# A change to a kernel

A Trainium2 kernel in Tile. Each change is traced through the code before it is run; then its result is given, and at the end why.

## The inputs

From the reference program:

~~~python
D_MODEL = 2048
BATCH = 1
SEQ = 128
DEPTH = 2
DEC_BATCH = 1
DEC_SEQ = 128
PAST_LEN = 128
GRID_W = 64
CHUNK = 128
QBLOCK = 128
A_WIDTH = 1024
A_GROUPS = 8
A_GDIM = A_WIDTH // A_GROUPS
NA_HEADS = 16
NA_HEAD_DIM = 64
NA_WIDTH = NA_HEADS * NA_HEAD_DIM
NA_KH_MAX = 8
NA_KW = 16
D_FF = 4 * D_MODEL
ROPE_THETA = 10000.0
EPS = 1e-6
N_MOD = 6
IN_COLS = 2 * A_WIDTH + 3 * NA_WIDTH + 2 * D_MODEL
SPLITS = [int(s) for s in np.cumsum([A_WIDTH, A_WIDTH, NA_WIDTH, NA_WIDTH, NA_WIDTH, D_MODEL])]
kernel_name = 'hybrid_gmlp_natten_prefix_diffusion_step'
_first_inputs = setup_inputs
_narrow_inputs = setup_inputs
~~~

The reference program's inputs, by name, type and shape:

~~~text
x_prompt: float32 [1, 128, 2048]
x_sample: float32 [1, 128, 2048]
cache_ctx_k: float32 [1, 2, 16, 128, 64]
cache_ctx_v: float32 [1, 2, 16, 128, 64]
c: float32 [1, 2048]
c_ctx: float32 [2048]
w_mod: float32 [2, 2048, 12288]
b_mod: float32 [2, 12288]
g_pre_mix: float32 [2, 2048]
g_post_mix: float32 [2, 2048]
g_pre_ffn: float32 [2, 2048]
g_post_ffn: float32 [2, 2048]
w_in: float32 [2, 2048, 9216]
sgu_ln_g: float32 [2, 1024]
sgu_ln_b: float32 [2, 1024]
sgu_w: float32 [2, 8, 128, 128]
sgu_b: float32 [2, 8, 128]
na_rpb: float32 [2, 16, 15, 31]
w_pa: float32 [2, 1024, 2048]
w_pb: float32 [2, 1024, 2048]
w_out: float32 [2, 2048, 2048]
w_ff1: float32 [2, 2048, 8192]
w_ff2: float32 [2, 8192, 2048]
~~~

## The kernel

This version passes the check below. Parts that the changes do not touch are left out, as marked.

~~~python
import numpy as np
import concourse.bass as bass
import concourse.tile as tile
from concourse import mybir
from concourse.masks import make_identity
F32 = mybir.dt.float32
BF16 = mybir.dt.bfloat16
F32R = mybir.dt.float32r
U8 = mybir.dt.uint8
AF = mybir.ActivationFunctionType
OP = mybir.AluOpType
AX = mybir.AxisListType
D = 2048
T = 256
DEPTH = 2
EPS = 1e-6
NEG = -3.0e38
RAW_BUFS = 6
MOD_BUFS = 4
SPLIT_BUFS = 4
HELD = 10
RAW_HELD = 3
BUFS = 42
S2_BUFS = 6
LEAD = 7
START_MODS = [2, 2, 2, 2, 4, 4, 0]
MOD_QUADS = []
for _l in range(DEPTH):
    for _ms in ((1, 0), (2,), (4, 3), (5,)):
        MOD_QUADS += [(_l, _m, _q) for _q in range(4) for _m in _ms]
BG_LIMIT = 5.0
MOD_LIMIT = [2.0, 2.0, 2.0, 2.0]
START_SPLIT = 3
FINE_MODS = [0, 4, 4, 0, 0, 0, 0]
ENDS = [20, 33, 44, 48]
PE_QUADS = set(range(11)) | {12, 14, 16, 18, 38, 42}
FIN_LAG = 4
MOD_AGE = 4
START_BUFS = 6
PACE = [0.6, 0.92, 0.92, 0.92]
S_START = 60
S_STEP = 4
MOD_ON_PE = [n in PE_QUADS for n in range(48)]
LAST = [11, 4, 11, 4]
CHAIN_AT = (0, 1, 3, 4, 6, 7, 9, 11, 12)
AHEAD = [0] * 9 + [1, 2, 3, 4, 5, 6] + [6] * 6 + [7, 8, 9]
SWAP16 = [i ^ 16 for i in range(32)]
class Job:
    __slots__ = ("src", "raw", "group", "kh", "parts", "mod", "fine", "after")
    def __init__(self, src, group=None, kh=0, mod=None, fine=False):
        self.src, self.group, self.kh, self.mod, self.fine = src, group, kh, mod, fine
        self.raw = self.parts = None
        self.after = 0
class Group:
    __slots__ = ("n", "tok", "rhs", "post", "ps", "part", "acc")
    def __init__(self, n, rhs, post, tok=False):
        self.n, self.rhs, self.post, self.tok = n, rhs, post, tok
        self.ps = self.acc = None
        self.part = False
def _metered(load, key, fn, fixed, per_k):
    def call(out, *a, **k):
        n = 1
        for d in out.shape[1:]:
            n *= d
        load[key] += fixed + per_k * n / 1000.0
        return fn(out, *a, **k)
    return call
class _Meter:
    def __init__(self, load, eng):
        self.load, self.eng = load, eng
    def __getattr__(self, name):
        fast = name in ("tensor_scalar", "tensor_copy")
        return _metered(self.load, "dve", getattr(self.eng, name), 0.08, 0.55 if fast else 1.05)
def body(tc, io):
    nc = tc.nc
    pools = [
        tc.tile_pool(name="const", bufs=1),
        tc.tile_pool(name="u4", bufs=BUFS),
        tc.tile_pool(name="s2", bufs=S2_BUFS),
        tc.tile_pool(name="tiny", bufs=16),
        tc.tile_pool(name="psm", bufs=2, space=bass.MemoryType.PSUM),
        tc.tile_pool(name="psa", bufs=4, space=bass.MemoryType.PSUM),
        tc.tile_pool(name="psd", bufs=1, space=bass.MemoryType.DRAM),
# ... lines 84 to 87 left out
    def u4(dt=F32, name="u4"):
        return u4p.tile([128, 1024], dt, tag="u4", name=name)
    def s2(dt=F32):
        return s2p.tile([128, 512], dt, tag="s2", name="s2")
    def tiny(n):
        return tinyp.tile([128, 16], F32, tag="tiny", name="tiny")[:, :n]
    def aux():
        return psa.tile([128, 512], F32, tag="aux", name="aux")
    def v4(t, n=4):
        return t.rearrange("p (b t) -> p b t", b=n)
    def f(t):
        return t.bitcast(F32)
    load = dict(dve=0.0, act=0.0)
    act = _metered(load, "act", nc.scalar.activation, 0.2, 0.83)
    dve = _Meter(load, nc.vector)
    tt = dve.tensor_tensor
    X = {}
    def load_x(src):
        for c in range(4):
            X[c] = v4(u4())
            nc.sync.dma_start(X[c], src[:, 4 * c:4 * c + 4, :])
    cT = cst.tile([128, 16, 2], F32, name="cT")
    nc.sync.dma_start(cT, io["cT"])
    bmod = cst.tile([128, DEPTH, 6, 16], F32, name="bmod")
    gv = cst.tile([128, DEPTH, 4, 16], F32, name="gv")
    nc.sync.dma_start(bmod, io["bmod"])
    nc.sync.dma_start(gv, io["gv"])
    ropec = cst.tile([128, 2, 128], F32, name="ropec")
    cmask = cst.tile([128, 128], U8, name="cmask")
    csw = cst.tile([128, 16, 32], F32, name="csw")
    dve.memset(csw, 0.0)
    act(csw[:, :, 0:2], cT, AF.Silu)
    sbc = cst.tile([128, 2, D], F32, name="sbc")
    c2 = sbc[:, 0, :32]
    nc.sync.dma_start(c2, io["c2"].rearrange("g (p f) -> (g p) f", f=32))
    act(c2, c2, AF.Silu)
    ident = cst.tile([128, 128], F32, name="ident")
    make_identity(nc, ident)
    ones = cst.tile([128, 128], F32, name="ones")
    dve.memset(ones, 1.0)
    epsb = cst.tile([128, 1], F32, name="epsb")
    dve.memset(epsb, EPS)
    neg = cst.tile([128, 1], F32, name="neg")
    dve.memset(neg, NEG)
    sd = psd.tile([2, D], F32, name="sd")
    mv = cst.tile([128, DEPTH, 6, 16, 2], F32, name="mv")
    junk = cst.tile([128, 1024], BF16, name="junk")
    dump = cst.tile([128, 512], BF16, name="dump")
    gd = psd.tile([DEPTH, 2, 2, D], F32, name="gd")
    ready = set()
    def mat(l, m, kt, g):
        assert (l, m, kt) in ready
        return mv[:, l, m, kt, g:g + 1]
    def derive(l, m, k0, nk):
        ready.update((l, m, k) for k in range(k0, k0 + nk))
        d = mv[:, l, m, k0:k0 + nk, :]
        if m in (1, 4):
            g = gv[:, l, 0 if m == 1 else 2, k0:k0 + nk]
            dve.scalar_tensor_tensor(d, d, 1.0, g[:, :, None].to_broadcast([128, nk, 2]), op0=OP.add, op1=OP.mult)
        elif m in (2, 5):
            g = gv[:, l, 1 if m == 2 else 3, k0:k0 + nk]
            tt(d, d, g[:, :, None].to_broadcast([128, nk, 2]), op=OP.mult)
    def mod_dot(job):
        l, m, q, k = job.mod
        if k == 0:
# ... lines 153 to 164 left out
    bg, bgm = [], []
    def pump(queue):
        if queue:
            try:
                next(queue[0])
            except StopIteration:
                queue.pop(0)
    def drain(queue):
        while queue:
            pump(queue)
    def mod_fin(l, m, k0, nb, accs_ps):
        accs = s2()[:, :128 * nb]
        act(accs, accs_ps[:, :128 * nb], AF.Copy)
        for _ in range(FIN_LAG):
# ... lines 179 to 187 left out
        tt(d, d, bm, op=OP.add)
        derive(l, m, k0, nb)
    def mod_mm(job):
        l, m, q, k = job.mod
        nk, k0, nb = (4, 4 * (k % 4), 2) if job.fine else (2, 2 * k, 4)
# ... lines 193 to 202 left out
    def mod_jobs(n):
        l, m, q = MOD_QUADS[n]
        return [Job(io["wm"][8 * n + k], mod=(l, m, q, k), fine=n < 2) for k in range(8)]
    def quad():
        return v4(u4(F32R)), v4(u4(F32R))
    def rms_cols(src):
        r = tiny(src.shape[1])
        act(r, src, AF.Sqrt, bias=epsb, scale=1.0 / D)
        dve.reciprocal(r, r)
        return r
    def spread(r):
        o = aux()
        for g in range(2):
            nc.tensor.transpose(o[:, 128 * g:128 * g + 128], r[:, g:g + 1].to_broadcast([128, 128]), ident)
        return o
    def fold(acc, sq, first):
        s = v4(sq)
        tt(s[:, 0:2, :], s[:, 0:2, :], s[:, 2:4, :], op=OP.add)
        if first:
            tt(acc, s[:, 0, :], s[:, 1, :], op=OP.add)
        else:
            tt(s[:, 0, :], s[:, 0, :], s[:, 1, :], op=OP.add)
            tt(acc, acc, s[:, 0, :], op=OP.add)
    def h_part(todo, tiles, r2, l, ma, mb, c, steps, flush):
        def finish():
            t, s = todo.pop(0)
            tt(low[:, s, :], t[:, s, :], f(high[:, s, :]), op=OP.subtract)
        t, (high, low) = tiles
        for b0, n in steps:
            s = slice(b0, b0 + n)
            if r2 is not None:
                tt(t[:, s, :], X[c][:, s, :], r2[:, None, :T].to_broadcast([128, n, T]), op=OP.mult)
            for b in range(b0, b0 + n):
                for g in range(2):
                    w = t[:, b, 128 * g:128 * g + 128]
                    sc, sh = mat(l, ma, 4 * c + b, g), mat(l, mb, 4 * c + b, g)
                    if g == 0 or n == 1:
                        dve.tensor_scalar(w, w, sc, sh, op0=OP.mult, op1=OP.add)
                    else:
                        act(w, w, AF.Identity, scale=sc, bias=sh)
            act(high[:, s, :], t[:, s, :], AF.Copy)
            todo.append((t, s))
            if len(todo) > 1:
                finish()
        while flush and todo:
            finish()
    def split(job):
        wh, wl = v4(u4(F32R, "wh"), 2), v4(u4(F32R, "wl"), 2)
        r = v4(job.raw, 2)
        act(wh, r, AF.Copy)
        tt(wl, r, f(wh), op=OP.subtract)
        job.parts = (wh, wl)
    def mm_half(job, gs=(0, 1)):
        G = job.group
        if G.ps is None:
            G.ps = psm.tile([128, 1024], F32, tag="mm", name="mm")
        wh, wl = job.parts
        n = (2 if job.kh < 2 else 4) if G.part else 2 * G.n
        for j in range(2):
            kt = 2 * job.kh + j
            hl = [h[:, kt % 4, :] for h in G.rhs[kt // 4]]
            first, last = kt % n == 0, kt % n == n - 1
            if G.tok:
                for g in gs:
                    o = G.ps[:, 512 * g:512 * g + 512]
                    hh, lo = (h[:, 128 * g:128 * g + 128] for h in hl)
                    nc.tensor.matmul(o, hh, wh[:, j, :], start=first, stop=False)
                    nc.tensor.matmul(o, hh, wl[:, j, :], start=False, stop=False)
                    nc.tensor.matmul(o, lo, wh[:, j, :], start=False, stop=last)
            else:
                hh, lo = hl
                for b in range(4):
                    o = G.ps[:, T * b:T * b + T]
                    s = slice(128 * b, 128 * b + 128)
                    kw = dict(skip_group_check=True)
                    nc.tensor.matmul(o, wh[:, j, s], hh, start=first and b % 2 == 0, stop=False, **kw)
                    nc.tensor.matmul(o, wh[:, j, s], lo, start=False, stop=False, **kw)
                    nc.tensor.matmul(o, wl[:, j, s], hh, start=False, stop=last, **kw)
    def gtiles(src, G):
        return [Job(src[k], G, k) for k in range(G.n)]
    def mixing(l, hs):
        S = {}
        st = S.setdefault
        pre, seq = [], []
        def open_layer():
            S["wsT"] = u4()
            nc.sync.dma_start(S["wsT"], io["wsT"][l])
            for n in ("lng", "lnb", "bs"):
                t = u4()
                nc.sync.dma_start(t, io[n][l:l + 1, :].to_broadcast([128, 1024]))
                S[n] = t
        def post_av(a):
            def post(ps, gs):
                if a == 0 and gs[0] == 0:
                    S["av"] = [u4(), u4()]
                for g in gs:
                    act(S["av"][g][:, 512 * a:512 * a + 512], ps[:, 512 * g:512 * g + 512], AF.Gelu_apprx_tanh)
            return post
        def post_au(a):
            def post(ps):
                t = u4()
                act(t, ps, AF.Gelu_apprx_tanh)
                st("u", []).append(t)
                if a == 0:
                    open_layer()
                else:
                    bg.append(sgu())
            return post
        def sgu():
# ... lines 312 to 322 left out
                dve.scalar_tensor_tensor(ag[:, 2:3], ag[:, 0:1], -1.0, ag[:, 3:4], op0=OP.mult, op1=OP.mult)
                yield
                act(a, a, AF.Identity, scale=ag[:, 3:4], bias=ag[:, 2:3])
                yield
                tt(a, a, S["lng"], op=OP.mult)
                yield
                tt(a, a, S["lnb"], op=OP.add)
                yield
            del S["lng"], S["lnb"]
            ws = v4(S["wsT"], 8)
            bs = v4(S["bs"], 8)
            ya = [quad() for _ in range(2)]
            for k in range(4):
                o = aux()
                for j in range(2):
                    for g in range(2):
                        gi = 2 * k + j
                        nc.tensor.matmul(o[:, T * j + 128 * g:T * j + 128 * g + 128],
                                         S["av"][g][:, 128 * gi:128 * gi + 128], ws[:, gi, :], start=True, stop=True)
                yield
                t = s2()
# ... lines 344 to 348 left out
                yield
                hi, lo = (h[:, 2 * (k % 2):2 * (k % 2) + 2, :] for h in ya[k // 2])
                act(hi, t, AF.Copy)
                yield
                tt(lo, t, f(hi), op=OP.subtract)
            for n in ("av", "u", "wsT", "bs"):
                del S[n]
            S["yav"] += ya
        S["yav"], S["ybv"], S["mg"] = [], [], 0
        def rope(ap):
            sh = v4(s2())
            dve.stream_shuffle(sh, ap, SWAP16)
            tt(ap, ap, ropec[:, 0:1, :].to_broadcast([128, 4, 128]), op=OP.mult)
            yield
            tt(sh, sh, ropec[:, 1:2, :].to_broadcast([128, 4, 128]), op=OP.mult)
            tt(ap, ap, sh, op=OP.add)
        def post_q(a):
            def post(ps):
                t = u4()
                act(t, ps, AF.Copy, scale=0.125)
                st("q", []).append(v4(t))
                bg.append(rope(v4(t)[:, :, 128:]))
            return post
        def post_k(a):
            def post(ps):
                p = v4(ps)
                if a == 0:
                    S["kp"] = u4()
                t = v4(u4())
                nc.sync.dma_start(t[:, :, 128:], io["ckT"][l][:, 4 * a:4 * a + 4, :])
                act(t[:, :, :128], p[:, :, 128:], AF.Copy)
                act(v4(S["kp"], 8)[:, 4 * a:4 * a + 4, :], p[:, :, :128], AF.Copy)
                st("kx", []).append(t)
                bg.append(rope(t[:, :, :128]))
                if a == 1:
                    nc.sync.dma_start(io["state_k"][l], S["kp"])
            return post
        def post_v(a):
            def post(ps, gs):
                if a == 0:
                    S["v"] = [u4(), u4()]
                    load_bias(0)
                    S["cv"] = u4()
                    nc.sync.dma_start(S["cv"], io["cv"][l])
                for g in range(2):
                    act(S["v"][g][:, 512 * a:512 * a + 512], ps[:, 512 * g:512 * g + 512], AF.Copy)
                if a == 1:
                    nc.sync.dma_start(io["state_v"][l], S["v"][0])
                    bg.append(attention())
            return post
        def load_bias(t):
            b = s2()
            nc.sync.dma_start(b, io["bias"][l, t])
            S["bias", t] = b
        def attention():
            yb = [quad() for _ in range(2)]
            for t in range(4):
# ... lines 406 to 417 left out
                P = u4()
                p4 = v4(P)
                for s, e in ((0, 0), (1, 1), (1, 0), (0, 1)):
# ... lines 421 to 423 left out
                    else:
                        act(p4[:, 2 * s:2 * s + 2, 128:], o[:, :, 128:], AF.Copy)
                if t < 3:
                    load_bias(t + 1)
                mx, sm = tiny(4), tiny(4)
                dve.tensor_reduce(mx, p4, axis=AX.X, op=OP.max, negate=True)
                yield
                for i in range(4):
                    act(p4[:, i, :], p4[:, i, :], AF.Exp, bias=mx[:, i:i + 1], scale=1.0, accum_out=sm[:, i:i + 1])
                yield
                dve.reciprocal(sm, sm)
                yield
                for i in range(4):
                    act(p4[:, i, :], p4[:, i, :], AF.Copy, scale=sm[:, i:i + 1])
                yield
                pw, pc = aux(), aux()
                for i in range(4):
                    nc.tensor.transpose(pw[:, 128 * i:128 * i + 128], p4[:, i, :128], ident)
                for i in range(4):
                    nc.tensor.transpose(pc[:, 128 * i:128 * i + 128], p4[:, i, 128:], ident)
                tw, tcx = s2(), s2()
                act(tw, pw, AF.Copy)
                act(tcx, pc, AF.Copy)
                yield
                yield
                o = aux()
                for b in range(2):
                    for e, (w, p) in enumerate(((S["v"][1], tw), (S["cv"], tcx))):
                        for s in range(2):
                            h, i = 2 * (2 * t + b) + s, 2 * s + b
                            nc.tensor.matmul(o[64 * s:64 * s + 64, 128 * b:128 * b + 128], w[:, 64 * h:64 * h + 64],
                                             p[:, 128 * i:128 * i + 128], start=e == 0, stop=e == 1)
                hi, lo = (h[:, 2 * (t % 2):2 * (t % 2) + 2, 128:] for h in yb[t // 2])
                act(hi, v4(o)[:, 0:2, :], AF.Copy)
                yield
                tt(lo, v4(o)[:, 0:2, :], f(hi), op=OP.subtract)
            for t in range(2):
                sc = [aux(), aux()]
                kp = v4(S["kp"], 8)
                for b in range(4):
# ... lines 464 to 468 left out
                P = u4()
# ... lines 470 to 508 left out
        def until(key):
            def go():
                while not S[key]:
                    pump(bg)
            return go
        def post_gate(key):
            def post(ps, gs):
                t = u4()
                act(t, ps, AF.Tanh, scale=0.5)
                S[key] = t
            return post
        def post_pa(j):
            def post(ps, gs):
                t = S.pop("sg")
                dve.scalar_tensor_tensor(t, t, 1.0, ps, op0=OP.add, op1=OP.mult)
                m[j] = t
            return post
        def post_pb(j):
            def post(ps, gs):
                t = S.pop("sg")
                dve.scalar_tensor_tensor(t, t, 1.0, ps, op0=OP.add, op1=OP.mult)
                bg.append(merge(t, m.pop(j)))
            return post
        def merge(t, ma):
            tt(t, t, ma, op=OP.add)
            yield
            yield
            for e in range(2):
                o = aux()
                for b in range(2):
                    for g in range(2):
                        c = 512 * g + 256 * e + 128 * b
                        nc.tensor.transpose(o[:, T * b + 128 * g:T * b + 128 * g + 128], t[:, c:c + 128], ident)
                if e == 0:
                    mg.append(quad())
                    out = mg[-1]
                hi, lo = (h[:, 2 * e:2 * e + 2, :] for h in out)
                act(hi, v4(o, 2), AF.Copy, scale=0.5)
                yield
                yield
                dve.scalar_tensor_tensor(lo, v4(o, 2), 0.5, f(hi), op0=OP.mult, op1=OP.subtract)
                S["mg"] += 1
        def merged(n):
            def go():
                while S["mg"] < n:
                    pump(bg)
            return go
        Y = new_out(l, 2)
        def post_out(o):
            def post(ps, gs):
                if o == 0:
                    load_rows(io["x"] if l == 0 else xd)
                out_stats(Y, ps, o, gs)
            return post
# ... lines 563 to 593 left out
    def new_out(l, m):
        return {"l": l, "m": m, "st": [tiny(4) for _ in range(2)]}
    def load_rows(src):
        for o in range(4):
            X[o] = v4(u4(), 2)
            nc.sync.dma_start(X[o], src[:, o])
    def load_gate(Y):
        def go():
            l, m = Y["l"], Y["m"]
            o = aux()
            nc.tensor.transpose(o[:32, :128], mv[:, l, m].rearrange("p k g -> p (k g)"), ident)
            t = s2()[:32, :128]
            act(t, o[:32, :128], AF.Copy)
            d = gd[l, m // 3]
            nc.sync.dma_start(d.rearrange("g (k p) -> k g p", p=128), t)
            Y["y"] = []
            for k in range(4):
                y = v4(u4(), 2)
                Y["y"].append(y)
                for g in range(2):
                    nc.sync.dma_start(y[:, g, :], d[g:g + 1, 512 * k:512 * k + 512].to_broadcast([128, 512]))
        return go
    def out_stats(Y, src, o, gs):
        src = v4(src, 2)
        for g in gs:
            act(dump, src[:, g, :], AF.Square, accum_out=Y["st"][g][:, o:o + 1])
        for g in gs[::-1]:
            y = Y["y"][o][:, g, :]
            tt(y, src[:, g, :], y, op=OP.mult)
    def ffn(l, hs):
        seq = []
        Y = new_out(l, 5)
        acc = []
        def post_ff1(hid):
            def post(ps):
                t = u4()
                act(t, ps, AF.Relu)
                act(t, t, AF.Square)
                hid.append(quad())
                hi, lo = hid[-1]
                act(hi, v4(t), AF.Copy)
                tt(lo, v4(t), f(hi), op=OP.subtract)
            return post
        def post_ff1_rows(hid):
            def turn(t, g):
                yield
                o = aux()
                for b in range(4):
                    nc.tensor.transpose(o[:, 128 * b:128 * b + 128], t[:, 128 * b:128 * b + 128], ident)
                hi, lo = (h[:, :, 128 * g:128 * g + 128] for h in hid[0])
                act(hi, v4(o), AF.Copy)
                yield
                tt(lo, v4(o), f(hi), op=OP.subtract)
            def post(ps, gs):
                for g in gs:
                    if g == 0:
                        hid.append(quad())
                    t = s2()
                    act(t, ps[:, 512 * g:512 * g + 512], AF.Relu)
                    act(t, t, AF.Square)
                    bg.append(turn(t, g))
            return post
        def post_ff2(c, o):
            def post(ps, gs):
                if c == 0:
                    acc.append(u4())
                    act(acc[o], ps, AF.Copy)
                elif c < 3:
                    tt(acc[o], acc[o], ps, op=OP.add)
                else:
                    for g in gs:
                        w = slice(512 * g, 512 * g + 512)
                        tt(acc[o][:, w], acc[o][:, w], ps[:, w], op=OP.add)
                    out_stats(Y, acc[o], o, gs)
            return post
        for c in range(4):
            hid = []
            for o in range(4):
                rows = c == o == 0
                seq.append(gtiles(io["f1"][l, 4 * c + o],
                                  Group(8, hs, (post_ff1_rows if rows else post_ff1)(hid), rows)))
            for o in range(4):
                seq.append(gtiles(io["f2"][l, o, 8 * c:8 * c + 8], Group(8, hid, post_ff2(c, o), True)))
        return seq, Y
    def chain(Y, hs, nxt, spill, g):
        def rms(st):
            s = tiny(1)
            dve.tensor_reduce(s, st, axis=AX.X, op=OP.add)
            return rms_cols(s)
        r = rms(Y["st"][g])
        yield
        st = tiny(4)
        for o in range(4):
            x = X[o][:, g, :]
            dve.scalar_tensor_tensor(x, Y["y"][o][:, g, :], r, x, op0=OP.mult, op1=OP.add)
            if nxt is None:
                nc.sync.dma_start(io["y"][:, o, g], x)
                continue
            act(dump, x, AF.Square, accum_out=st[:, o:o + 1])
            if spill is not None:
                nc.sync.dma_start(spill[:, o, g], x)
        if nxt is None:
            return
        yield
        r2 = rms(st)
        yield
        ln, ma, mb = nxt
        w = slice(128 * g, 128 * g + 128)
        xr = {}
        def scaled(o):
            if o < 4:
                xr[o] = s2()
                dve.tensor_scalar(xr[o], X[o][:, g, :], r2, None, op0=OP.mult)
        scaled(0)
        yield
        last = None
        for o in range(4):
            if g == 0:
                hs.append(quad())
            scaled(o + 1)
            ps = aux()
            x = xr.pop(o)
            for b in range(4):
                nc.tensor.transpose(ps[:, 128 * b:128 * b + 128], x[:, 128 * b:128 * b + 128], ident)
            if last is not None:
                tt(*last, op=OP.subtract)
            t, ps = v4(s2()), v4(ps)
            if o % 2 == 0:
                for m, src, op in ((ma, ps, OP.mult), (mb, t, OP.add)):
                    mat(ln, m, 4 * o, g), mat(ln, m, 4 * o + 3, g)
                    tt(t, src, mv[:, ln, m, 4 * o:4 * o + 4, g:g + 1].to_broadcast([128, 4, 128]), op=op)
            else:
                for b in range(4):
                    act(t[:, b, :], ps[:, b, :], AF.Identity, scale=mat(ln, ma, 4 * o + b, g),
                        bias=mat(ln, mb, 4 * o + b, g))
            hi, lo = (h[:, :, w] for h in hs[o])
            act(hi, t, AF.Copy)
            last = lo, t, f(hi)
            yield
        tt(*last, op=OP.subtract)
    modi = [0]
    items, loads, mloads, mods = [], [], [], []
    def take_quads(n):
        r = []
        for k in range(modi[0], modi[0] + n):
            r += [(j, MOD_ON_PE[k]) for j in mod_jobs(k)]
        modi[0] += n
        mods.extend(r)
        mloads.extend(j for j, _ in r)
        return r
    def lay(seq):
        for s in seq:
            if not isinstance(s, list):
                items.append(s)
                continue
            for j in s:
                items.append((j, (0, 1), True))
                loads.append(j)
    def lay_halves(jobs, nows=None):
        for g in range(2):
            for k, j in enumerate(jobs):
                if nows is not None:
                    items.append(nows(8 * g + k))
                items.append((j, (g,), g == 1))
        loads.extend(jobs)
    def to_end(n, halves, k):
        def go():
            P["end"] = 8 * n
            pace(halves, k)
        return go
    def pace(halves, k):
        P["t0"], P["m0"] = P["t"], P["md"]
        P["ml"] = MOD_LIMIT[k]
        P["rate"] = (P["end"] - P["md"]) / (halves * PACE[k])
    def need(n):
        def go():
            while P["md"] < 8 * n:
                advance()
                one_mod()
            drain(bgm)
        return go
    def held(on):
        def go():
            P["held"], P["cap"] = on, HELD if on else SPLIT_BUFS
        return go
    def ahead(p):
        P["cap"] = HELD - max(0, p if p < 8 else 8 if p < 16 else p - 8) + AHEAD[p]
    chains = [[], []]
    def step(g, n, *args):
        def go():
            if n == 0:
                chains[g].append(chain(*args, g))
            if n in CHAIN_AT and chains[g]:
                pump(chains[g])
        return go
    hs = [[] for _ in range(2 * DEPTH)]
    def start_rest():
        nc.sync.dma_start(ropec, io["rope"])
        start["m"] = u4()[:, :128]
        nc.sync.dma_start(start["m"], io["cmask"])
        nc.sync.dma_start(sd.rearrange("g (p f) -> (g p) f", f=32), c2)
    def start_mask():
        dve.tensor_copy(cmask, start["m"])
    start = {}
    def start_norm():
        acc = s2()[:, :T]
        for c in range(4):
            sq = u4()
            act(v4(sq), X[c], AF.Square)
            fold(acc, sq, c == 0)
        o = aux()
        for g in range(2):
            nc.tensor.matmul(o[:, 2 * g:2 * g + 2], acc[:, 128 * g:128 * g + 128], ones[:, 0:2], start=True, stop=True)
        act(acc, spread(rms_cols(o[:, 0:4:2]))[:, :T], AF.Copy)
        start["r2"] = acc
        scale_x(0)
    def scale_x(*cs):
        for c in cs:
            tt(X[c], X[c], start["r2"][:, None, :].to_broadcast([128, 4, T]), op=OP.mult)
    def start_h(c, steps=((0, 1), (1, 1), (2, 2))):
        def go():
            drain(bgm)
            if steps[0][0] == 0:
                start["t"] = X[c], quad()
                hs[0].append(start["t"][1])
            if P["cap"] == 0:
                P["cap"] = 1
                advance()
            h_part([], start["t"], None, 0, 1, 0, c, steps, True)
            P["cap"] = SPLIT_BUFS if c == 3 else START_SPLIT
        return go
    def load_s():
        P["free"] = True
        pace(8 * (18 + 4 + 4 - LEAD), 0)
    def spread_s(force=False):
        while P["s"] and (force or P["t"] >= P["s0"]):
            g, k = P["s"].pop(0)
            nc.sync.dma_start(sbc[:, g, k], sd[g:g + 1, k].to_broadcast([128, 1024]))
            P["s0"] += S_STEP
    seqs = [mixing(0, hs[0]), ffn(0, hs[1]), mixing(1, hs[2]), ffn(1, hs[3])]
    lead = seqs[0][0][:LEAD]
    for gt in lead:
        gt[0].group.part = True
    def more(i, n, nxt):
        items.append(n)
        mloads.extend(j for j, _ in nxt[:n])
        del nxt[:n]
    def lead_job(j):
        j.after = len(mloads)
        items.append((j, (0, 1), True))
        loads.append(j)
    first = take_quads(2)
    mods[:] = nxt = [first[8 * m + 4 * c + k] for c in range(2) for m in range(2) for k in range(4)]
    mloads[:] = [j for j, _ in nxt[:8]]
    nxt = nxt[8:]
    load_x(io["xT"])
    items += [4, start_norm, lambda: drain(bgm), 4, start_h(0, ((0, 1), (1, 1))), lambda: scale_x(1, 2, 3)]
    for i, gt in enumerate(lead):
        if i == LEAD - 1:
            items.append(start_h(0, ((2, 2),)))
        lead_job(gt[0])
        more(i, FINE_MODS[i], nxt)
    for q in range(4):
        for i, gt in enumerate(lead):
            if i == LEAD - 1 and q < 3:
                items.append(start_h(q + 1))
            for j in gt[2 * q:2 * q + 2] if q else gt[1:2]:
                lead_job(j)
            if i == 4 and q < 2:
                items.append(start_mask if q else start_rest)
            if q < 3:
                if i == 0:
                    nxt = take_quads(2)
                    del mloads[-16:]
                more(i, START_MODS[i], nxt)
    items.append(load_s)
    xd = psd.tile([128, 4, 2, 512], F32, name="xd")
    take_quads(len(MOD_QUADS) - 8)
    lay(seqs[0][0][LEAD:-LAST[0]])
    for i in range(1, 5):
        seq, Y = seqs[i - 1]
        items += [need((12, 24, 36, 48)[i - 1]), load_gate(Y)]
        lay(seq[-LAST[i - 1]:-1])
        items.insert(len(items) - 8, held(True))
        items.append(need(ENDS[i - 1]))
        args = (Y, hs[i], (i // 2, 1, 0) if i % 2 == 0 else (i // 2, 4, 3), xd if i == 2 else None) if i < 4 else (
            Y, None, None, None)
        def first(p, a=args):
            def go():
                if p >= 8:
                    step(0, p - 8, *a)()
                    ahead(p - 8)
            return go
        lay_halves(seq[-1], first)
        if i == 4:
            items += [step(1, p, *args) for p in range(2)]
            break
        def second(p, a=args):
            def go():
                step(0, p + 8, *a)()
                step(1, p, *a)()
                ahead(p + 8)
            return go
        lay_halves(seqs[i][0][0], second)
        items.append(held(False))
        items.append(to_end(ENDS[i], 8 * (24 if i == 2 else 30), i))
        lay(seqs[i][0][1:-LAST[i]])
    P = dict(held=False, nl=0, nm=0, ns=0, live=0, mlive=0, sp=0, cap=0, md=0, t=0, free=False, ml=0.0, t0=0, m0=0, rate=0.0, s0=S_START,
             s=[(g, slice(k, k + 1024)) for g in range(2) for k in (0, 1024)], end=8 * ENDS[0])
    def fetch(j, name):
        j.raw = u4(name=name)
        j.after = P["t"]
        nc.sync.dma_start(j.raw, j.src)
    def advance():
        while True:
            moved = False
            if P["nm"] < min(len(mloads), P["end"]) and P["mlive"] < MOD_BUFS + (START_BUFS if P["nm"] < 64 else 0):
                fetch(mloads[P["nm"]], "mraw")
                P["mlive"] += 1
                P["nm"] += 1
                moved = True
            if P["nl"] < len(loads) and P["live"] < (RAW_HELD if P["held"] else RAW_BUFS) and loads[P["nl"]].after <= P["nm"]:
                fetch(loads[P["nl"]], "raw")
                P["nl"] += 1
                P["live"] += 1
                moved = True
            if P["ns"] < P["nl"] and P["sp"] < P["cap"]:
                split(loads[P["ns"]])
                P["ns"] += 1
                P["sp"] += 1
                P["live"] -= 1
                moved = True
            if not moved:
                return
    def one_mod():
        j, on_pe = mods[P["md"]]
        if not on_pe:
            spread_s(True)
        (mod_mm if on_pe else mod_dot)(j)
        P["md"] += 1
        P["mlive"] -= 1
    def quota():
        return P["m0"] + P["rate"] * (P["t"] - P["t0"])
    def ease(n):
        for k in load:
            load[k] = max(0.0, load[k] - 2.62 * n)
    for it in items:
        if callable(it):
            if not P["free"]:
                advance()
            it()
        elif isinstance(it, int):
            for _ in range(it):
                advance()
                one_mod()
        else:
            advance()
            job, gs, last = it
            pump(bgm)
            if max(load.values()) < BG_LIMIT:
                pump(bg)
            mm_half(job, gs)
            P["sp"] -= last
            P["t"] += len(gs) / 2 if job.group.tok else 1
            spread_s()
            if P["free"] and P["md"] < min(P["nm"], P["end"], quota()) and P["t"] - mods[P["md"]][0].after >= MOD_AGE:
                if not mods[P["md"]][1]:
                    if load["dve"] < P["ml"]:
                        one_mod()
                elif P["md"] + 1 < P["nm"] and P["t"] - mods[P["md"] + 1][0].after >= MOD_AGE:
                    one_mod()
                    one_mod()
            ease(len(gs) / 2)
            G = job.group
            if G.part and job.kh in (0, 1, 3, 5, 7):
                if job.kh == 0:
                    G.acc = u4()
                    act(G.acc, G.ps, AF.Copy)
                else:
                    tt(G.acc, G.acc, G.ps, op=OP.add)
                G.ps = None
                if job.kh == 7:
                    G.post(*((G.acc, gs) if G.tok else (G.acc,)))
                    G.acc = None
            elif job.kh == G.n - 1:
                G.post(*((G.ps, gs) if G.tok else (G.ps,)))
                if last:
                    G.ps = None
    ms.__exit__(None, None, None)
    for p in reversed(pools):
        p.__exit__(None, None, None)
def _tiles(w):
    n, g = w.shape[-2] // 256, w.shape[-1] // 512
    w = w.reshape(w.shape[:-2] + (n, 2, 128, g, 512))
    w = np.moveaxis(w, -2, -5)
    w = np.swapaxes(w, -3, -2)
    return np.ascontiguousarray(w).reshape(w.shape[:-2] + (1024,))
def _layout(I):
    f32 = np.float32
    L = DEPTH
    A = {}
    xx = np.concatenate([I["x_prompt"][0], I["x_sample"][0]], axis=0)
    A["x"] = xx.reshape(2, 128, 4, 512).transpose(1, 2, 0, 3)
    A["xT"] = xx.T.reshape(16, 128, T).transpose(1, 0, 2)
    cc = np.stack([I["c_ctx"], I["c"][0]], axis=-1)
    A["cT"] = cc.reshape(16, 128, 2).transpose(1, 0, 2)
    A["bmod"] = I["b_mod"].reshape(L, 6, 16, 128).transpose(3, 0, 1, 2)
    A["gv"] = np.stack([I["g_pre_mix"], I["g_post_mix"], I["g_pre_ffn"], I["g_post_ffn"]], axis=1).reshape(
        L, 4, 16, 128).transpose(3, 0, 1, 2)
    A["wi"] = _tiles(I["w_in"])
# ... lines 1004 to 1006 left out
    A["f1"] = _tiles(I["w_ff1"])
    A["f2"] = _tiles(I["w_ff2"])
# ... lines 1009 to 1026 left out
    rows = np.arange(2)
# ... lines 1028 to 1033 left out
    A["cmask"] = np.tile(~ok, (2, 2)).astype(f32)
# ... lines 1035 to 1046 left out
def kernel(**inputs):
# ... lines 1048 to 1051 left out
    io = {}
    for n, a in arrays.items():
        io[n] = nc.dram_tensor(n, a.shape, mybir.dt.from_np(a.dtype), kind="ExternalInput").ap()
    for n, s in (("y", (128, 4, 2, 512)), ("state_k", (DEPTH, 128, 1024)), ("state_v", (DEPTH, 128, 1024))):
        io[n] = nc.dram_tensor(n, s, F32, kind="ExternalOutput").ap()
# ... lines 1057 to 1065 left out
~~~

## The check

Each version is built for the chip and then run in the instruction-level simulator with its race detector on. The run must end, and the outputs must be finite and agree with the reference within bounds. A version can fail by a data race, a semaphore race, a deadlock, NaN or inf, wrong values, a read of memory that it has not written, or a refusal by the build. The simulator fills memory that was never written with NaN and refuses most reads of bytes that still belong to an earlier tile. Tile gives a tile its slot at its first write; tiles of one tag take their slots in the order in which the code first writes them, while other ready work may be reordered; a deadlock over slots is found when the kernel is built.

## Change 1, to the kernel above

~~~diff
--- before.py
+++ after.py
@@ -18,8 +18,8 @@
 RAW_BUFS = 6
 MOD_BUFS = 4
 SPLIT_BUFS = 4
-HELD = 10
-RAW_HELD = 3
+HELD = 11
+RAW_HELD = 2
 BUFS = 42
 S2_BUFS = 6
 LEAD = 7
@@ -29,11 +29,11 @@
     for _ms in ((1, 0), (2,), (4, 3), (5,)):
         MOD_QUADS += [(_l, _m, _q) for _q in range(4) for _m in _ms]
 BG_LIMIT = 5.0
-MOD_LIMIT = [2.0, 2.0, 2.0, 2.0]
+MOD_LIMIT = [4.0, 2.0, 3.0, 2.0]
 START_SPLIT = 3
 FINE_MODS = [0, 4, 4, 0, 0, 0, 0]
 ENDS = [20, 33, 44, 48]
-PE_QUADS = set(range(11)) | {12, 14, 16, 18, 38, 42}
+PE_QUADS = set(range(11)) | {14}
 FIN_LAG = 4
 MOD_AGE = 4
 START_BUFS = 6
@@ -41,9 +41,10 @@
 S_START = 60
 S_STEP = 4
 MOD_ON_PE = [n in PE_QUADS for n in range(48)]
-LAST = [11, 4, 11, 4]
-CHAIN_AT = (0, 1, 3, 4, 6, 7, 9, 11, 12)
-AHEAD = [0] * 9 + [1, 2, 3, 4, 5, 6] + [6] * 6 + [7, 8, 9]
+LAST = [11, 6, 11, 6]
+CHAIN_AT = (0, 1, 3, 3, 6, 7, 7.5, 9, 10.5, 11, 12.5), (0, 1.5, 3, 3, 6, 8, 8.5, 10, 10.5, 12, 12.5)
+AHEAD = [(0, 0)] * 5 + [(1, 0), (2, 1), (2, 2), (3, 2), (4, 2), (4, 3), (4, 3), (5, 4)] + [(5, 5)] * 3 + [
+    (6, 5), (6, 6), (7, 6), (7, 7), (8, 8), (9, 9), (9, 9), (9, 9)]
 SWAP16 = [i ^ 16 for i in range(32)]
 class Job:
     __slots__ = ("src", "raw", "group", "kh", "parts", "mod", "fine", "after")
@@ -246,11 +247,14 @@
                 finish()
         while flush and todo:
             finish()
-    def split(job):
-        wh, wl = v4(u4(F32R, "wh"), 2), v4(u4(F32R, "wl"), 2)
-        r = v4(job.raw, 2)
-        act(wh, r, AF.Copy)
-        tt(wl, r, f(wh), op=OP.subtract)
+    def split_high(job):
+        wh = v4(u4(F32R, "wh"), 2)
+        act(wh, v4(job.raw, 2), AF.Copy)
+        job.parts = (wh,)
+    def split_low(job):
+        wh, = job.parts
+        wl = v4(u4(F32R, "wl"), 2)
+        tt(wl, v4(job.raw, 2), f(wh), op=OP.subtract)
         job.parts = (wh, wl)
     def mm_half(job, gs=(0, 1)):
         G = job.group
@@ -329,6 +333,8 @@
                 tt(a, a, S["lnb"], op=OP.add)
                 yield
             del S["lng"], S["lnb"]
+            yield
+            yield
             ws = v4(S["wsT"], 8)
             bs = v4(S["bs"], 8)
             ya = [quad() for _ in range(2)]
@@ -436,6 +442,7 @@
                 for i in range(4):
                     act(p4[:, i, :], p4[:, i, :], AF.Copy, scale=sm[:, i:i + 1])
                 yield
+                yield
                 pw, pc = aux(), aux()
                 for i in range(4):
                     nc.tensor.transpose(pw[:, 128 * i:128 * i + 128], p4[:, i, :128], ident)
@@ -531,6 +538,7 @@
             return post
         def merge(t, ma):
             tt(t, t, ma, op=OP.add)
+            yield
             yield
             yield
             for e in range(2):
@@ -623,27 +631,22 @@
     def ffn(l, hs):
         seq = []
         Y = new_out(l, 5)
-        acc = []
-        def post_ff1(hid):
-            def post(ps):
-                t = u4()
-                act(t, ps, AF.Relu)
-                act(t, t, AF.Square)
-                hid.append(quad())
-                hi, lo = hid[-1]
-                act(hi, v4(t), AF.Copy)
-                tt(lo, v4(t), f(hi), op=OP.subtract)
-            return post
-        def post_ff1_rows(hid):
+        acc, done = [], [0] * 4
+        def turned():
+            while min(done) < 2:
+                pump(bg)
+            done[:] = [0] * 4
+        def post_ff1(hid, o):
             def turn(t, g):
                 yield
-                o = aux()
+                ps = aux()
                 for b in range(4):
-                    nc.tensor.transpose(o[:, 128 * b:128 * b + 128], t[:, 128 * b:128 * b + 128], ident)
-                hi, lo = (h[:, :, 128 * g:128 * g + 128] for h in hid[0])
-                act(hi, v4(o), AF.Copy)
-                yield
-                tt(lo, v4(o), f(hi), op=OP.subtract)
+                    nc.tensor.transpose(ps[:, 128 * b:128 * b + 128], t[:, 128 * b:128 * b + 128], ident)
+                hi, lo = (h[:, :, 128 * g:128 * g + 128] for h in hid[o])
+                act(hi, v4(ps), AF.Copy)
+                yield
+                tt(lo, v4(ps), f(hi), op=OP.subtract)
+                done[o] += 1
             def post(ps, gs):
                 for g in gs:
                     if g == 0:
@@ -669,11 +672,10 @@
         for c in range(4):
             hid = []
             for o in range(4):
-                rows = c == o == 0
-                seq.append(gtiles(io["f1"][l, 4 * c + o],
-                                  Group(8, hs, (post_ff1_rows if rows else post_ff1)(hid), rows)))
+                seq.append(gtiles(io["f1"][l, 4 * c + o], Group(8, hs, post_ff1(hid, o), True)))
             for o in range(4):
-                seq.append(gtiles(io["f2"][l, o, 8 * c:8 * c + 8], Group(8, hid, post_ff2(c, o), True)))
+                jobs = gtiles(io["f2"][l, o, 8 * c:8 * c + 8], Group(8, hid, post_ff2(c, o), True))
+                seq += [jobs[:6], turned, jobs[6:]] if o == 0 else [jobs]
         return seq, Y
     def chain(Y, hs, nxt, spill, g):
         def rms(st):
@@ -706,19 +708,15 @@
                 dve.tensor_scalar(xr[o], X[o][:, g, :], r2, None, op0=OP.mult)
         scaled(0)
         yield
-        last = None
         for o in range(4):
             if g == 0:
                 hs.append(quad())
-            scaled(o + 1)
             ps = aux()
             x = xr.pop(o)
             for b in range(4):
                 nc.tensor.transpose(ps[:, 128 * b:128 * b + 128], x[:, 128 * b:128 * b + 128], ident)
-            if last is not None:
-                tt(*last, op=OP.subtract)
             t, ps = v4(s2()), v4(ps)
-            if o % 2 == 0:
+            if o == 0:
                 for m, src, op in ((ma, ps, OP.mult), (mb, t, OP.add)):
                     mat(ln, m, 4 * o, g), mat(ln, m, 4 * o + 3, g)
                     tt(t, src, mv[:, ln, m, 4 * o:4 * o + 4, g:g + 1].to_broadcast([128, 4, 128]), op=op)
@@ -728,9 +726,11 @@
                         bias=mat(ln, mb, 4 * o + b, g))
             hi, lo = (h[:, :, w] for h in hs[o])
             act(hi, t, AF.Copy)
-            last = lo, t, f(hi)
+            scaled(o + 1)
+            if o:
+                yield
+            tt(lo, t, f(hi), op=OP.subtract)
             yield
-        tt(*last, op=OP.subtract)
     modi = [0]
     items, loads, mloads, mods = [], [], [], []
     def take_quads(n):
@@ -774,16 +774,18 @@
         return go
     def held(on):
         def go():
-            P["held"], P["cap"] = on, HELD if on else SPLIT_BUFS
+            P["held"], P["cap"], P["low"] = on, HELD if on else SPLIT_BUFS, 99
         return go
     def ahead(p):
-        P["cap"] = HELD - max(0, p if p < 8 else 8 if p < 16 else p - 8) + AHEAD[p]
+        own = HELD - max(0, p if p < 8 else 8 if p < 16 else p - 8)
+        P["cap"], P["low"] = own + AHEAD[p][0], own + AHEAD[p][1]
+        advance()
     chains = [[], []]
     def step(g, n, *args):
         def go():
             if n == 0:
-                chains[g].append(chain(*args, g))
-            if n in CHAIN_AT and chains[g]:
+                chains[g][:] = [chain(*args, g)]
+            for _ in range(CHAIN_AT[g].count(n)):
                 pump(chains[g])
         return go
     hs = [[] for _ in range(2 * DEPTH)]
@@ -883,6 +885,7 @@
                 if p >= 8:
                     step(0, p - 8, *a)()
                     ahead(p - 8)
+                    step(0, p - 7.5, *a)()
             return go
         lay_halves(seq[-1], first)
         if i == 4:
@@ -890,15 +893,17 @@
             break
         def second(p, a=args):
             def go():
+                step(1, p, *a)()
                 step(0, p + 8, *a)()
-                step(1, p, *a)()
                 ahead(p + 8)
+                step(0, p + 8.5, *a)()
+                step(1, p + 0.5, *a)()
             return go
         lay_halves(seqs[i][0][0], second)
         items.append(held(False))
         items.append(to_end(ENDS[i], 8 * (24 if i == 2 else 30), i))
         lay(seqs[i][0][1:-LAST[i]])
-    P = dict(held=False, nl=0, nm=0, ns=0, live=0, mlive=0, sp=0, cap=0, md=0, t=0, free=False, ml=0.0, t0=0, m0=0, rate=0.0, s0=S_START,
+    P = dict(held=False, nh=0, done=0, low=99, nl=0, nm=0, ns=0, live=0, mlive=0, cap=0, md=0, t=0, free=False, ml=0.0, t0=0, m0=0, rate=0.0, s0=S_START,
              s=[(g, slice(k, k + 1024)) for g in range(2) for k in (0, 1024)], end=8 * ENDS[0])
     def fetch(j, name):
         j.raw = u4(name=name)
@@ -917,10 +922,13 @@
                 P["nl"] += 1
                 P["live"] += 1
                 moved = True
-            if P["ns"] < P["nl"] and P["sp"] < P["cap"]:
-                split(loads[P["ns"]])
+            if P["nh"] < P["nl"] and P["nh"] - P["done"] < P["cap"]:
+                split_high(loads[P["nh"]])
+                P["nh"] += 1
+                moved = True
+            if P["ns"] < P["nh"] and P["ns"] - P["done"] < P["low"]:
+                split_low(loads[P["ns"]])
                 P["ns"] += 1
-                P["sp"] += 1
                 P["live"] -= 1
                 moved = True
             if not moved:
@@ -936,7 +944,7 @@
         return P["m0"] + P["rate"] * (P["t"] - P["t0"])
     def ease(n):
         for k in load:
-            load[k] = max(0.0, load[k] - 2.62 * n)
+            load[k] = max(0.0, load[k] - 2.9 * n)
     for it in items:
         if callable(it):
             if not P["free"]:
@@ -953,7 +961,7 @@
             if max(load.values()) < BG_LIMIT:
                 pump(bg)
             mm_half(job, gs)
-            P["sp"] -= last
+            P["done"] += last
             P["t"] += len(gs) / 2 if job.group.tok else 1
             spread_s()
             if P["free"] and P["md"] < min(P["nm"], P["end"], quota()) and P["t"] - mods[P["md"]][0].after >= MOD_AGE:
@@ -977,8 +985,7 @@
                     G.acc = None
             elif job.kh == G.n - 1:
                 G.post(*((G.ps, gs) if G.tok else (G.ps,)))
-                if last:
-                    G.ps = None
+                G.ps = None
     ms.__exit__(None, None, None)
     for p in reversed(pools):
         p.__exit__(None, None, None)
~~~

### Trace

1. Hunks in diff order.
- Constants: `HELD` 11, `RAW_HELD` 2 (tag u4, 42 slots); `MOD_LIMIT`; `PE_QUADS` cut to 0..10 and 14; `LAST` 6 for ffn; `CHAIN_AT` becomes two tuples, one per g, some entries fractional; `AHEAD` becomes pairs.
- `split` becomes `split_high` and `split_low`.
- Extra `yield`s in sgu, attention and merge.
- ffn: every ff1 group is tok and is transposed by the background generator `turn` (aux PSUM, tag s2); a `turned` callable goes inside the first f2 group.
- chain: the `lo` subtraction moves behind a yield inside each o.
- `held`, `ahead`, `step`, `first`, `second`: new counters and half steps. `P`: `sp` is replaced by `nh`, `done`, `low`. `ease` 2.9. `G.ps = None` after every half.

2. `split_high`/`split_low`. `ns < nh` keeps the low split behind the high one, and `job.parts = (wh,)` is unpacked by `wh, = job.parts`. Is a pair complete when `mm_half` reads it? Let d be `done` when the g=1 pass of the last group starts. `own` makes the limits d+11+AHEAD at every p. At p=8 low reaches d+13 and index d+8 is read. At p=12 it is d+15, and d+12 is read. At p=15 it is d+16, and d+15 is read. High is never below low. `RAW_HELD` 2 allows a gap of two between high and low, and the largest gap in AHEAD is two. At p=23 the high limit is d+20, which is cap 4 once `done` is d+16. `AHEAD` has 5+8+3+8 = 24 entries for p 0..23. Complete.

3. u4 slots. At the start of the final ffn group: 22 split tiles, 2 raws, 8 hid, 4 X, 4 gate rows and 1 acc give 41 of 42. One group earlier a second acc makes 42. A mod raw still live there would only delay the newest split: the slot comes back after a matmul whose own pair was written earlier, so no cycle follows. During the g=1 pass each job returns a pair, while the first `hs` quad arrives at p=6, when most hid tiles are free. No stall is shown.

4. `G.ps = None` for each half. The g=0 pass posts `ps[:, 0:512]`; the g=1 pass takes a new psm tile and writes only columns 512..1023. Does any post read the other half? `out_stats` loops `for g in gs`, `post_ff2` with c=3 slices by g, `post_av` slices by g, and the new ff1 post does too. Each half is one 2 KiB bank with its own `start=first`. psm takes 4 banks and aux 4, which makes 8. The halves stay separate.

5. ffn. `hid.append(quad())` runs in o order, so `hid[o]` exists when `turn` runs. Can f2 read a `hid` that is not yet written? Jobs 0..5 cover kt 0..11, that is hid 0..2; `turned` guards hid 3. A turn takes 3 pumps, so an o takes 6. hid[2] has 8 ff1 jobs plus 5 f2 jobs before kh=4 reads it, so 13 pumps if the load stays under 5.0. Per job ACT gains about 1.05 and DVE about 1.16 from splitting, against 2.9 eased; mods in ffn start only under 2.0. `need(24)` before the first ffn tail should find its mods done, since pacing heads for 33 quads. That is slack without a hard guard, and mod_dot's load is not printed. `done` returns to zero in `turned` before the next c adds to it. `LAST` 6 fits: a c now has 10 entries, and the last six are jobs[:6], `turned`, jobs[6:] and o=1..3.

6. mods. Quads 12, 16, 18, 38 and 42 move to mod_dot, whose lines are partly left out. The first dot quad is still 11, so `spread_s(True)` comes at the same place. PE pairs stay even because a quad holds 8 jobs.

7. Chain into a following layer. The generator needs 11 pumps: r; x update; r2; scaled(0); o=0; then two each for o=1, 2, 3. `CHAIN_AT[0]` has 11 entries: hs[0] is complete at 6, hs[1] at 7.5, hs[2] at 10.5 and hs[3] at 12.5, while the jobs need them at 8, 10, 12 and 14. `CHAIN_AT[1]` also has 11: 6, 8.5, 10.5 and 12.5 against 8, 10, 12 and 14. `second` calls `step(1, p)` and `step(1, p + 0.5)`, so every fractional entry is hit.

8. The final chain, i == 4, has `nxt` None. Pump 1 runs `r = rms(Y["st"][g])` and yields. Pump 2 updates x and issues `nc.sync.dma_start(io["y"][:, o, g], x)`. For g=0, `first` calls `step(0, p - 8)` and `step(0, p - 7.5)`; n=0 and n=1 are both in `CHAIN_AT[0]`, so two pumps run.

9. Are two pumps made for g=1? The unchanged line is `items += [step(1, p, *args) for p in range(2)]`, with no half step and then `break`. n=0: `chains[1]` is set and `count(0)` is 1, so one pump. n=1: `CHAIN_AT[1]` is `(0, 1.5, 3, 3, ...)`, so `count(1)` is 0 and no pump follows. The old shared tuple contained 1. No later item touches `chains[1]`, and after the item loop only the manual schedule and the pools are closed.

10. Consequence: for g=1 the residual update and the four DMAs to `io["y"][:, o, 1]` are never emitted. No other printed line writes `io["y"]`. The first half of `y` is right; the second half is memory that nothing wrote, which the simulator holds as NaN. Nothing on chip reads it, so no unwritten-read refusal is due before the output check.

11. Ranking. The missing second pump is certain on every schedule. The f2 read of hid[2] depends on load and appears to have slack; the slot count is tight without a cycle. The build and run should end, with the g=1 half of `y` not finite.

Verdict before the run: it produces NaN or inf (chance of passing: 3 in 100).

### Result

The version produced NaN or inf.

~~~text
output 0 (1, 128, 2048): relative error 2.854e-06 (under 2e-2 is asked for); farthest at (0, 125, 928): 34.37953186035156 for 34.37895202636719
output 1 (1, 128, 2048): relative error nan (under 2e-2 is asked for); farthest at (0, 0, 0): nan for -13.636969566345215; 262144 of 262144 elements are not finite
output 2 (1, 2, 16, 128, 64): relative error 2.398e-06 (under 2e-2 is asked for); farthest at (0, 1, 7, 109, 41): 21.582664489746094 for 21.582834243774414
output 3 (1, 2, 16, 128, 64): relative error 2.409e-06 (under 2e-2 is asked for); farthest at (0, 0, 10, 12, 7): 26.407323837280273 for 26.407466888427734
~~~

## Trying a fix

Steps 9 and 10 found it: output 1's 262144 non-finite elements are 128 by 2048, the whole g=1 half. `range(2)` never reaches the 1.5 in `CHAIN_AT[1]`. A repair must supply that second pump; changing the final items leaves the inner chains' timing alone.

~~~diff
--- before.py
+++ after.py
@@ -890,5 +890,5 @@
         lay_halves(seq[-1], first)
         if i == 4:
-            items += [step(1, p, *args) for p in range(2)]
+            items += [step(1, p, *args) for p in (0, 1.5)]
             break
         def second(p, a=args):
~~~

Position 0 creates the g=1 chain and pumps it once; 1.5 occurs once in `CHAIN_AT[1]`, so the second pump updates x and issues the four `io["y"]` stores. Inner chains still get their 11 pumps, and no new tile of tag u4 is taken. The NaN could have hidden a wrong g=1 value in an earlier layer, and the added reads give the race detector new work, but output 0 came out right through the same `chain` code. Chance of passing: 93 in 100.

The patched version passed the check.

The pass confirms that the second pump emits the g=1 stores and that the g=1 values, which the NaN had hidden, agree with the reference. It is a cure: it adds no ordering and gives up no part of the change, since `CHAIN_AT[1]` keeps its 1.5. The printed code shows no second place to mend. The patched version was not run on a chip, and no run tested the change's other hunks singly.

## Why change 1 failed

The deciding rule comes from the code: a generator advances only when it is pumped, and stores behind its first `yield` are not emitted unless a second pump comes. Before the change both halves shared one tuple that contained 1, so the unchanged tail of the last layer made both pumps. A chip would be harmed by the failing version too, since no instruction there writes that half.

The trace in hindsight. The forecast was right, and by the real cause. Step 9 decided it and step 10 carried it to the unwritten half. One phrase is false, without effect on the verdict: step 1 puts the `lo` subtraction behind a yield inside each o, but `if o:` skips that yield for o=0, as the count in step 7 has it. Recounted and confirmed: 24 `AHEAD` entries, 11 pumps and 11 entries in each tuple, 41 and 42 slots, 13 pumps before `kh=4`, 1.05 and 1.16 per split. Step 5's doubt about hid[2] was settled by the failing run, for the g=0 and the g=1 rows: it reached its outputs without a refused read. Step 3's slot doubt closes because the program was built and ran. Step 6 and the mod load in step 5 rested on `mod_dot`, partly left out.

To carry over. When a schedule table that decides when a generator is pumped gets new keys, list for every call site the values it passes, the final layer's shortened tail included, and count that the pumps reach the generator's last store.
